# A change to a kernel

A Trainium2 kernel in raw Bass. Each change is traced through the code before it is run; then its result is given, and at the end why.

## The inputs

From the reference program:

~~~python
D_MODEL = 1024
BATCH = 1
SEQ = 256
DEPTH = 2
HEAD_DIM = 64
HEADS_PER_GROUP = 8
DILATION_GROUPS = ((128, 1), (512, 4), (2048, 16))
N_GROUPS = len(DILATION_GROUPS)
N_ATTN_HEADS = N_GROUPS * HEADS_PER_GROUP
QKV_WIDTH = N_ATTN_HEADS * HEAD_DIM
ATTN_OUT = HEADS_PER_GROUP * HEAD_DIM
CONV_WIDTH = D_MODEL
CONV_K = 3
D_FF = ((8 * D_MODEL // 3) + 127) // 128 * 128
IN_WIDTH = 3 * QKV_WIDTH + 3 * CONV_WIDTH + 2 * D_MODEL
NUM_BUCKETS = 32
MAX_DISTANCE = 2048
BLOCK = 128
N_SUB = 3
EPS = 1e-6
NEG_INF = -1e30
MLSTM_INNER = 2 * D_MODEL
MLSTM_HEADS = 4
MLSTM_HEAD_DIM = MLSTM_INNER // MLSTM_HEADS
MLSTM_CONV = 4
QKV_BLOCK = 4
MLSTM_CHUNK = 128
S5_GROUP = 16
S5_GROUPS = D_MODEL // S5_GROUP
S5_STATE = 64
S5_CHUNK = 128
DT_MIN = 0.001
DT_MAX = 0.1
D_FF_2 = 2816
N_EXPERTS = 8
TOP_K = 2
N_EVEN = (DEPTH + 1) // 2
N_ODD = DEPTH // 2
DEEPNORM_ALPHA = (2 * DEPTH) ** 0.25
DEEPNORM_BETA = (8 * DEPTH) ** -0.25
LN_EPS = 1e-5
_drawn_inputs = setup_inputs
def setup_inputs(seed=0):
    out = dict(first_inputs(seed))
    for name, value in second_inputs(seed + 1).items():
        if name != "x":
            out[name + "_2"] = value
    return out
def setup_inputs(seed=0):
    import zlib
    import numpy as np
    out = dict(_drawn_inputs(seed))
    spreads = {}
    factors = {'ada_b_2': 3.736,
     'ln_mix_g_2': 3.49,
     'ln_mix_b_2': 3.45,
     'ln_ffn_g_2': 3.708,
     'ln_ffn_b_2': 3.578,
     'mlstm_conv_b_2': 8.0,
     'mlstm_norm_w_2': 8.0,
     'mlstm_skip_2': 8.0,
     's5_lambda_re_2': 64.0,
     's5_lambda_im_2': 64.0,
     's5_b_re_2': 64.0,
     's5_b_im_2': 62.944,
     's5_c_re_2': 41.848,
     's5_c_im_2': 59.536,
     's5_log_dt_2': 60.096,
     's5_b_glu_2': 8.0}
    for name, (base, spread) in spreads.items():
        noise = np.random.default_rng([zlib.crc32(name.encode()), seed]).standard_normal(out[name].shape)
        drawn = base * np.exp(spread * noise) if base else spread * noise
        out[name] = __import__('jax').numpy.asarray(drawn.astype(out[name].dtype))
    for name, factor in factors.items():
        out[name] = (out[name] * factor).astype(out[name].dtype)
    return out
~~~

## The kernel

This version passes the check below. Parts that the changes do not touch are left out, as marked.

~~~python
from contextlib import ExitStack
import numpy as np
import concourse.bass as bass
from concourse import mybir
F32 = mybir.dt.float32
U32 = mybir.dt.uint32
I32 = mybir.dt.int32
ALU = mybir.AluOpType
ACT = mybir.ActivationFunctionType
AX = mybir.AxisListType.X
P = 128
D = 1024
S = 256
DEPTH = 2
DT = D // P
TT = S // P
FT = 22
HD = 64
HG = 8
NG = 3
# ... lines 21 to 25 left out
MT = 16
MH = 4
# ... lines 28 to 41 left out
SLOTS = 3
WIDE = 2 * FT * P
BANKS = 8
LIN = 4
NARROW = 96
class Linear:
    def __init__(self, chunks, groups, width, source, adas=0, **also):
        self.chunks, self.groups, self.width, self.source = chunks, groups, width, source
        self.adas, self.also = adas, also
        self.full, self.free = [0] * LIN, [0] * LIN
        self.at = []
        for j in range(chunks):
            row = []
            for m in range(groups):
                b = (j * groups + m) % LIN
                row.append((b, self.full[b], self.free[b]))
                self.free[b] += 1
                if m < groups - 1:
                    self.full[b] += 1
            self.at.append(row)
            if j == SLOTS - 1:
                self.per_full, self.per_free = list(self.full), list(self.free)
        self.order = [(kind, n) for n in range(max(chunks, adas))
                      for kind, many in (("ada", adas), ("main", chunks)) if n < many]
        both = bool(chunks and adas)
        self.rounds = (min(chunks, adas) if both else max(chunks, adas)) // SLOTS
        self.step = 2 if both else 1
    def counts(self):
        c = {"chunk": self.chunks + self.adas, "of " + self.source: self.chunks, **self.also}
        for b in range(LIN):
            c[f"full{b}"] = self.full[b]
            c[f"free{b}"] = self.free[b]
# ... lines 74 to 79 stand in the diff
        c[f"full{name[1:]}"] = n
        c[f"free{name[1:]}"] = n
    return c
def with_(counts, **more):
    return {**counts, **more}
def stages():
    up = lambda src, adas=0: Linear(11, 4, 32 * P, src, adas)
    down = lambda src: Linear(4, 2, 44 * P, src)
# ... lines 88 to 111 left out
    second = {
# ... lines 113 to 124 left out
        "up3": up("up_3", 12), "down3": down("down_3"),
        "s5_b": with_(uses(b0=1, b1=1, b2=1, b3=1), s5_dt=1, s5_turns=1, s5_trig=1, s5_bar=1),
        "ln1": ln,
        "s5": with_(uses(b0=DT, b1=DT, b2=DT, b3=DT, b4=DT), turns=DT, waves=DT,
                    sums=DT, back=DT, reals=DT, states=DT),
        "s5_gelu": {"y": 1, "gelu": 1},
        "glu": Linear(4, 4, 32 * P, "glu"), "ln2": ln,
        "router": with_(uses(b4=2, b5=1), top=1, ratio=1, gate=1, picked=1),
# ... lines 133 to 141 stand in the diff
class Plan:
    def __init__(self):
        self.stage, self.base, self.period = {}, {}, {}
        total = {}
        for part, times in stages():
            start, run = dict(total), dict(total)
# ... lines 148 to 154 stand in the diff
                assert period["chunk"] % SLOTS == 0
            for name in part:
                self.period[name] = period
            total = {k: start.get(k, 0) + n * times for k, n in period.items()}
        self.total = total
class Place:
    def __init__(self, plan, name, rep=0):
        self.name, self.what, self.rep = name, plan.stage[name], rep
        self.base, self.period = plan.base[name], plan.period[name]
    def of(self, signal, k=0, i=0, per=0):
        n = self.base.get(signal, 0) + k
        for reg, step in ((self.rep, self.period.get(signal, 0)), (i, per)):
            if isinstance(reg, int):
                n = n + reg * step
            elif step:
                n = reg * step + n
        return n
    def slot(self, pos, i=0, step=1):
        n = self.base.get("chunk", 0) + pos
        use = n // SLOTS
        for reg, per in ((self.rep, self.period["chunk"] // SLOTS), (i, step)):
            if isinstance(reg, int):
                use = use + reg * per
            elif per:
                use = reg * per + use
        return n % SLOTS, use
def walk(p, loop, main=None, ada=None):
    lin, do = p.what, {"main": main, "ada": ada}
    first = SLOTS * lin.step * lin.rounds
# ... lines 184 to 188 left out
    else:
        first = 0
# ... lines 191 to 193 left out
def loop_on(eng):
    def loop(times):
        with eng.Fori(0, times) as i:
            yield i
    return loop
def at(i, step, k):
    return i * step + k if not isinstance(i, int) else i * step + k
class Steps:
    def __init__(self, eng, periods):
        self.eng, self.periods = eng, periods
        self.n, self.rounds = 0, []
# ... lines 205 to 207 left out
    def count(self, but=0):
# ... lines 209 to 212 left out
    def loop(self, name, times):
        with self.eng.Fori(0, times) as i:
            start = self.n
            self.rounds.append((i, self.periods.get(name, 1)))
            yield i
            self.rounds.pop()
            self.periods[name] = self.n - start
        self.n = start + self.periods[name] * times
# ... lines 221 to 234 left out
def build(nc, dram, out, periods):
    plan = Plan()
    with ExitStack() as ctx:
        sb = lambda name, shape, dt=F32: ctx.enter_context(nc.sbuf_tensor(name, shape, dt))
        sem = lambda name: ctx.enter_context(nc.semaphore(name))
        psum = ctx.enter_context(nc.psum_tensor("psum", [P, BANKS * 512], F32))
        bank = lambda b: psum[:, b * 512:(b + 1) * 512]
        half = lambda b, k=0: psum[:, b * 512 + k * S:b * 512 + (k + 1) * S]
        ring = sb("ring", [P, SLOTS, WIDE])
        x = sb("x_t", [P, DT, S])
        h = sb("h_t", [P, DT, S])
        work = sb("work", [P, 112 * S])
        vec = sb("vec", [P, VECS])
        ident = sb("ident", [P, P])
# ... lines 249 to 270 left out
        mid, act2 = tiles(0, FT), tiles(FT, 2)
# ... lines 272 to 287 left out
        row = lambda k: work[0:MH, (12 + k) * S:(13 + k) * S] if k < 4 else work[0:MH, (76 + k) * S:(77 + k) * S]
# ... lines 289 to 308 left out
        sel, sel_gate = tiles(24, TT), tiles(26, TT)
        gate_sel = tiles(28, TT)
        acc = tiles(36, DT)
        chosen = small[:, 152:152 + TT * NE]
        chosen_t, ranks_t = work[0:NE, 30 * S:31 * S], work[0:NE, 31 * S:32 * S]
        h_tok = flat(44, 8).rearrange("p (t n) -> p t n", t=TT)
# ... lines 315 to 322 left out
        signal = {k: sem(k.replace(" ", "_")) for k in sorted(plan.total)
                  if k != "chunk" and not k.startswith("of ")}
        bank_free = [signal[f"free{b}"] for b in range(BANKS)]
        bank_full = [signal[f"full{b}"] for b in range(BANKS)]
        chunk_in = [sem(f"chunk_in{s}") for s in range(SLOTS)]
        chunk_done = [sem(f"chunk_done{s}") for s in range(SLOTS)]
# ... lines 329 to 340 left out
        dve_done = sem("dve_done")
        pool_done = sem("pool_done")
        block = ctx.enter_context(nc.Block())
        def place(name, rep=0):
            return Place(plan, name, rep)
        def reads(p, b, k=0, i=0, per=0):
            return p.of(f"free{b}", k + 1, i, per)
        def products(p, b, k=0, i=0, per=0):
            return p.of(f"full{b}", k + 1, i, per)
        def last_ada(p):
            return p.slot(p.what.order.index(("ada", p.what.adas - 1)))
        def group_end(p, j, m, i, where):
            if m == p.what.groups - 1:
# ... lines 354 to 359 stand in the diff
                             (one_hot, dram["one_hot"]), (off_mask, dram["off_mask"]),
                             (table, dram["rel_bias"]),
                             (bgate[:, :], dram["b_gates"]),
                             (iota8[:, :], dram["iota8"])):
                sp.dma_start(dst, src).then_inc(small_in, 16)
            def stream(p):
                def load(source, width):
                    def chunk(n, i, where):
                        slot, use = where
                        src = dram[source][p.of("of " + source, n, i, SLOTS)]
                        sp.wait_ge(chunk_done[slot], use + 1)
# ... lines 371 to 381 stand in the diff
                else:
                    for n in names:
                        stream(place(n))
            sp.wait_ge(y_set_act, 2)
            sp.wait_ge(y_set_dve, 2)
            sp.dma_start(out.rearrange("b (t p) d -> p (b t) d", p=P), y_tok).then_inc(stored, 16)
            sp.wait_ge(stored, 16)
        @block.tensor
        def _(pe):
            loop = loop_on(pe)
            def chunk_landed(where):
                slot, use = where
                pe.wait_ge(chunk_in[slot], use * 16 + 16)
                return slot
            def close(ins, p, j, m, slot):
                b = p.what.at[j][m][0]
                if m == p.what.groups - 1:
# ... lines 399 to 407 stand in the diff
                    slot = chunk_landed(where)
                    for m in range(lin.groups):
                        b, _, k_free = lin.at[j][m]
                        pe.wait_ge(bank_free[b], reads(p, b, k_free, i, 0 if isinstance(i, int) else lin.per_free[b]))
                        for k in range(depth):
# ... lines 413 to 421 stand in the diff
                for k in range(DT):
                    mm = pe.matmul(half(b), ones[:, :], src[:, k, :], start=(k == 0), stop=(k == DT - 1))
                mm.then_inc(signal[f"full{b}"], 1)
            def norm(p):
                pe.wait_ge(bank_free[5], reads(p, 5))
                for k in range(DT):
                    pe.wait_ge(signal["squares"], p.of("squares", k + 1))
                    mm = pe.matmul(half(5), ones[:, :], h[:, k, :], start=(k == 0), stop=(k == DT - 1))
                mm.then_inc(signal["full5"], 1)
# ... lines 431 to 442 left out
            def ffn(up, down, ready=None):
                linear(up, lambda k, n: h[:, k, :], ready)
                for b in range(LIN):
                    pe.wait_ge(bank_free[b], reads(down, b))
                linear(down, lambda k, n: mid[:, k, :])
            def v_product(p):
                for j in range(3):
                    slot = chunk_landed(p.slot(j))
                    for m in range(4):
                        b, _, k_free = p.what.at[j][m]
                        t, n = m // 2, m % 2
                        pe.wait_ge(bank_free[b], reads(p, b, k_free))
# ... lines 455 to 459 left out
            def logits(p, g):
                for n in range(HG):
# ... lines 462 to 466 left out
                    pe.matmul(o[:, P:P + S], q[:, P:S], k, start=True, stop=True)\
                        .then_inc(signal[f"full{b}"], 1)
            def mix(p, g, lp):
                for n in range(HG):
# ... lines 471 to 476 left out
                    mm.then_inc(signal[f"full{b}"], 1)
# ... lines 478 to 555 left out
            slot = chunk_landed(p.slot(0))
# ... lines 557 to 568 left out
            for t in range(TT):
                for k in range(3 * MT):
                    src = (mq, mk, mvt)[k // MT][:, k % MT, t * P:(t + 1) * P]
# ... lines 572 to 608 left out
            parts = lambda t: ((0, 0),) if t == 0 else ((P, 0), (S, 1))
# ... lines 610 to 642 left out
            for r, src in enumerate((bar_re, bar_im)):
                for f in range(DT):
# ... lines 645 to 648 left out
                    if f % 4 == 3:
                        mm.then_inc(signal[f"full{b}"], 1)
            layer_norm(place("ln1"))
            p = place("s5")
            def states_in(f):
                pe.wait_ge(signal["h"], place("ln1").of("h", f + 1))
                for j in range(4):
# ... lines 656 to 659 left out
                    mm.then_inc(signal[f"full{j}"], 1)
# ... lines 661 to 690 left out
            for t in range(TT):
                for f in range(DT):
# ... lines 693 to 696 left out
                    if f % 4 == 3:
                        mm.then_inc(signal[f"full{b}"], 1)
# ... lines 699 to 701 left out
            for t in range(TT):
                pe.transpose(psum[0:NE, 5 * 512 + t * P:5 * 512 + (t + 1) * P],
                             chosen[:, t * NE:(t + 1) * NE], ident[:, :])
            for t in range(TT):
                mm = pe.matmul(psum[0:1, 5 * 512 + S:5 * 512 + S + NE], ones[:, 0:1],
                               chosen[:, t * NE:(t + 1) * NE], start=(t == 0), stop=(t == TT - 1))
            mm.then_inc(signal["full5"], 1)
            pe.wait_ge(bank_free[5], reads(p, 5, 0) + 1)
            pe.wait_ge(bank_free[4], reads(p, 4, 1))
            for t in range(TT):
# ... lines 712 to 765 stand in the diff
                    expert(e, NARROW)
                with pe.Else():
                    expert(e, S)
            layer_norm(place("ln3"))
            p = place("store")
            pe.wait_ge(signal["h"], place("ln3").of("h", DT))
            for t in range(TT):
                for f in range(DT):
# ... lines 774 to 777 left out
                    if f % 4 == 3:
                        mm.then_inc(signal[f"full{b}"], 1)
        @block.scalar
        def _(act):
            steps = Steps(act, periods["act"])
            def evacuate(p, mine, do):
                lin = p.what
                def chunk(j, i, where):
                    for m in mine:
                        b, _, k = lin.at[j][m]
                        act.wait_ge(*group_end(p, j, m, i, where))
                        do(j, m, i, half(b)).then_inc(bank_free[b], 1)
                walk(p, loop_on(act), chunk)
            def gated(p, func, buf, bias_col=None):
                lin = p.what
                def chunk(j, i, where):
                    for m in (0, 2):
                        b, _, k = lin.at[j][m]
                        act.wait_ge(*group_end(p, j, m, i, where))
                        act.wait_ge(bank_free[b + 1], reads(p, b + 1, k, i, 0 if isinstance(i, int) else lin.per_free[b]))
                        act.activation(buf[:, m // 2, :], half(b), func).then_inc(bank_free[b], 1)
                walk(p, loop_on(act), chunk)
# ... lines 800 to 823 left out
            def mix(p, g):
                for b in range(LIN):
                    act.wait_ge(bank_free[b], reads(p, b))
                for n in range(1, HG, 2):
                    act.wait_ge(bank_full[5], products(p, 5, n // 2))
                    act.activation(prob_t[:, n, :], bank(5)[:, 0:3 * P], ACT.Copy).then_inc(bank_free[5], 1)
                act.wait_ge(bank_full[7], products(p, 7))
                act.activation(o_g[:, g, 1, :], bank(7), ACT.Copy).then_inc(bank_free[7], 1)
# ... lines 832 to 881 left out
            for t in range(TT):
                for b in (0, 2):
                    act.wait_ge(*group_end(p, 0, t * LIN + b, 0, p.slot(0)))
                    act.activation(mv[:, t, b * 512:(b + 1) * 512], bank(b), ACT.Copy).then_inc(bank_free[b], 1)
            p = place("gates")
            act.wait_ge(bank_free[5], reads(p, 5, 0) + 1)
            act.activation(row(2), row(1), ACT.Abs).then_inc(act_done, steps.one())
            act.wait_ge(act_done, steps.count())
            act.activation(row(2), row(2), ACT.Exp, scale=-1.0).then_inc(act_done, steps.one())
            act.wait_ge(act_done, steps.count())
            act.activation(row(2), row(2), ACT.Ln, bias=1.0).then_inc(signal["gate_logs"], 1)
# ... lines 893 to 912 left out
            for f in range(DT):
# ... lines 914 to 922 left out
                if f > 1:
                    act.wait_ge(bank_full[4], products(p, 4, f - 2))
                    act.activation(y_t[:, f - 2, :], half(4), ACT.Copy).then_inc(bank_free[4], 1)
                act.wait_ge(signal["waves"], p.of("waves", f + 1))
            for f in (DT - 2, DT - 1):
                act.wait_ge(bank_full[4], products(p, 4, f))
                act.activation(y_t[:, f, :], half(4), ACT.Copy).then_inc(bank_free[4], 1)
# ... lines 930 to 933 left out
            for j in range(4):
                for m in (0, 2):
                    b, _, k = p.what.at[j][m]
                    act.wait_ge(*group_end(p, j, m + 1, 0, p.slot(j)))
# ... lines 938 to 942 left out
            p = place("router")
            act.wait_ge(signal["top"], p.of("top", 1))
            act.activation(small[:, 128:130], small[:, 128:130], ACT.Exp).then_inc(signal["ratio"], 1)
            p = place("tokens")
            for b in (1, 3):
                act.wait_ge(bank_full[b], products(p, b))
# ... lines 949 to 961 stand in the diff
            p = place("store")
            for b in (1, 3):
                act.wait_ge(bank_full[b], products(p, b))
                act.activation(y_tok[:, b // 2, (b % 2) * 512:(b % 2 + 1) * 512], bank(b), ACT.Copy)\
                    .then_inc(y_set_act, 1)
        @block.vector
        def _(dve):
            steps = Steps(dve, periods["dve"])
            def loop(p):
                return lambda times: steps.loop(f"{p.name} chunks", times)
            def ada_sums(p):
                def chunk(n, i, where):
                    slot, use = where
                    dve.wait_ge(chunk_in[slot], use * 16 + 16)
# ... lines 976 to 982 left out
                    e.then_inc(chunk_done[slot], 1)
                return chunk
            def ada_next(p, col, bias_cols):
                n = 4 * p.what.adas
                slot, use = last_ada(p)
                dve.wait_ge(chunk_done[slot], use + 2)
# ... lines 989 to 991 left out
            def evacuate(p, mine, do, sums=None):
                lin = p.what
                def chunk(j, i, where):
                    for m in mine:
                        dve.wait_ge(*group_end(p, j, m, i, where))
                        do(j, m, i, half(lin.at[j][m][0])).then_inc(bank_free[lin.at[j][m][0]], 1)
                walk(p, loop(p), chunk, sums)
            def gated(p, buf, dst, sums=None):
                lin = p.what
                def chunk(j, i, where):
                    for m in (1, 3):
                        b, _, k = lin.at[j][m]
                        dve.wait_ge(*group_end(p, j, m, i, where))
                        dve.wait_ge(bank_free[b - 1], reads(p, b - 1, lin.at[j][m - 1][2], i, 0 if isinstance(i, int) else lin.per_free[b - 1]) + 1)
                        o = dst[:, at(i, 6, 2 * j + m // 2), :]
                        dve.tensor_tensor(o, buf[:, m // 2, :], half(b), ALU.mult).then_inc(bank_free[b], 1)
                walk(p, loop(p), chunk, sums)
            def add_to_x(p, scale):
                lin = p.what
                for j in range(lin.chunks):
                    for m in range(lin.groups):
                        f, b = j * lin.groups + m, lin.at[j][m][0]
                        dve.wait_ge(*group_end(p, j, m, 0, p.slot(j)))
# ... lines 1015 to 1019 left out
            def mean_square(p, b, eps):
                dve.wait_ge(bank_full[b], products(p, b))
                dve.tensor_scalar(rms[:, :], half(b), 1.0 / D, eps, ALU.mult, ALU.add).then_inc(bank_free[b], 1)
# ... lines 1023 to 1332 left out
            for n in range(MH):
                for t in range(TT):
                    c, part = t * MH + n, hn[:, t, n * 512:(n + 1) * 512]
# ... lines 1336 to 1473 left out
            for j in range(4):
                for m in (0, 2):
                    b, _, k = p.what.at[j][m]
# ... lines 1477 to 1530 left out
            dve.wait_ge(bank_full[5], products(p, 5))
# ... lines 1532 to 1539 left out
            for b in (0, 2):
                dve.wait_ge(bank_full[b], products(p, b))
                dve.tensor_copy(h_tok[:, b // 2, (b % 2) * 512:(b % 2 + 1) * 512], bank(b)).then_inc(bank_free[b], 1)
            dve.memset(listed[:, NE, :], 0.0).then_inc(dve_done, steps.one())
            p = place("router")
            dve.wait_ge(bank_full[4], products(p, 4, 1))
# ... lines 1546 to 1549 left out
            def pick(e):
                dve.wait_ge(dve_done, steps.count())
                dve.tensor_copy(now[:, :], listed[:, e, :]).then_inc(dve_done, steps.one())
                dve.wait_ge(dve_done, steps.count())
                for t in range(TT):
                    dve.tensor_scalar(sel[:, t, :], time, now[:, t:t + 1], None, ALU.is_equal).then_inc(dve_done, steps.one())
                for t in range(TT):
                    e_last = dve.tensor_scalar(sel_gate[:, t, :], time, now[:, t:t + 1],
                                               now[:, TT + t:TT + t + 1], ALU.is_equal, ALU.mult)
                    if t < TT - 1:
                        e_last.then_inc(dve_done, steps.one())
                dve.wait_ge(dve_done, steps.count())
                e_last.then_inc(signal["picked"], 1)
            pick(0)
            dve.memset(acc[:, :, :], 0.0).then_inc(dve_done, steps.one())
# ... lines 1565 to 1586 stand in the diff
                                         x[:, f, :], ALU.mult, ALU.add).then_inc(dve_done, steps.one())
            dve.wait_ge(dve_done, steps.count())
            dve.sem_inc(x_summed, 1)
            layer_norm(place("ln3"), vcol("ln_ffn_g_2", DT, DT), vcol("ln_ffn_b_2", DT, DT))
            p = place("store")
            for b in (0, 2):
                dve.wait_ge(bank_full[b], products(p, b))
                dve.tensor_copy(y_tok[:, b // 2, (b % 2) * 512:(b % 2 + 1) * 512], bank(b))\
                    .then_inc(y_set_dve, 1)
        @block.gpsimd
        def _(pool):
            steps = Steps(pool, periods["pool"])
            for b in range(BANKS):
                pool.sem_inc(signal[f"free{b}"], 1)
            for s in range(SLOTS):
                pool.sem_inc(chunk_done[s], 1)
            def load_cond(row):
                src = bass.AP(dram["cond"].tensor, row * D, [[0, P], [1, D]])
                pool.dma_start(cond[:, :], src).then_inc(signal["cond_in"], 16)
# ... lines 1606 to 1608 left out
            pool.dma_start(dram["bias_rows"], bias_row[:, 0:383]).then_inc(rows_out, 16)
            pool.wait_ge(rows_out, 16)
            src = bass.AP(dram["bias_rows"].tensor, P - 1, [[383, NG * HG], [-1, P], [1, S]])
            pool.dma_start(dram["bias_table"], src).then_inc(table_out, 16)
            pool.wait_ge(table_out, 16)
            for l in range(DEPTH):
                for g in range(NG):
# ... lines 1616 to 1623 left out
                    src = dram["bias_table"][g * HG:(g + 1) * HG].rearrange("h i j -> i h j")
                    pool.dma_start(bias[:, :, :], src).then_inc(signal["bias_in"], 16)
                slot, use = last_ada(place("qk", l))
                pool.wait_ge(chunk_done[slot], use + 2)
# ... lines 1628 to 1630 left out
            pool.dma_start(w_gate_m, dram["m_gates"]).then_inc(mgate_in, 16)
            pool.dma_start(tri, dram["tri"]).then_inc(mgate_in, 16)
            for b in range(LIN):
                pool.wait_ge(bank_free[b], reads(place("ln0"), b))
            for dst, name in ((b_re, "s5_b_re"), (b_im, "s5_b_im"), (c_re, "s5_c_re"), (c_im, "s5_c_im"),
                              (time, "time")):
                pool.dma_start(dst, dram[name]).then_inc(s5_in, 16)
# ... lines 1638 to 1650 left out
            def reals(f):
                pool.wait_ge(signal["back"], p.of("back", f + 1))
                if f:
                    pool.wait_ge(bank_full[4], products(p, 4, f - 1))
# ... lines 1655 to 1669 left out
            pool.dma_start(w_router, dram["router"]).then_inc(route_in, 16)
def by_tile(w, per_chunk):
    k, n = w.shape
    t = w.reshape(k // P, P, n // P, P).transpose(2, 1, 0, 3).reshape(n // P, P, k)
    return t.reshape(-1, per_chunk, P, k).transpose(0, 2, 1, 3).reshape(-1, P, per_chunk * k)
def paired(a, b):
    k, n = a.shape
    both = np.stack([a.reshape(k, n // P, P), b.reshape(k, n // P, P)], axis=2)
    return by_tile(both.reshape(k, 2 * n), 4)
def by_output(w):
    k, n = w.shape
    return w.T.reshape(n // 512, 4, P, k).transpose(0, 2, 1, 3).reshape(n // 512, P, 4 * k)
# ... lines 1682 to 1689 stand in the diff
    w = w.reshape(n, 32, 4, 4)
    for b in range(32):
        t[:, b, :, b, :] = w[:, b]
    return t.reshape(n, P, P).transpose(1, 0, 2).reshape(1, P, n * P)
def states(w):
    t = np.zeros((ST, 2, 64, 2, 16), w.dtype)
# ... lines 1696 to 1698 left out
def columns(v):
# ... lines 1700 to 1718 left out
def layout(a):
    qkv = 3 * VW
    cat = lambda parts: np.concatenate(parts, axis=0)
    w_in = a["w_in"]
    part = lambda l, n: w_in[l][:, qkv + n * D:qkv + (n + 1) * D]
    two = range(DEPTH)
    arrays = {
# ... lines 1726 to 1732 left out
        "down": cat([by_tile(a["ffn_w_down"][l, n], 2) for l in two for n in range(2)]),
# ... lines 1734 to 1746 left out
        "m_gates": a["mlstm_w_gates_2"][0].reshape(3 * MT, P, 2 * MH).transpose(1, 0, 2),
        "m_out": by_tile(a["mlstm_w_out_2"][0], 2),
        "up_3": paired(a["ffn_w13_2"][0][:, 0:FT * P], a["ffn_w13_2"][0][:, FT * P:]),
        "down_3": by_tile(a["ffn_w2_2"][0], 2),
        "s5_b_re": states(a["s5_b_re_2"][0]), "s5_b_im": states(a["s5_b_im_2"][0]),
        "s5_c_re": states(a["s5_c_re_2"][0].transpose(0, 2, 1)),
# ... lines 1753 to 1760 stand in the diff
def s5_states(name, v):
    return np.repeat(v.reshape(-1), 64) if name == "s5_log_dt_2" else v
def program(nc, arrays, periods):
    dram = {}
    for name, a in arrays.items():
        dram[name] = nc.dram_tensor(f"in_{name}_dram", a.shape, mybir.dt.from_np(a.dtype),
                                    kind="ExternalInput").ap()
    dram["m_v_again"] = dram["m_v"]
    dram["bias_rows"] = nc.dram_tensor("bias_rows_dram", (NG * HG, 383), F32, kind="Internal").ap()
    dram["bias_table"] = nc.dram_tensor("bias_table_dram", (NG * HG, P, S), F32, kind="Internal").ap()
# ... lines 1771 to 1782 left out
~~~

## The check

Each version is built for the chip and then run in the instruction-level simulator with its race detector on. The run must end, and the outputs must be finite and agree with the reference within bounds. A version can fail by a data race, a semaphore race, a deadlock, NaN or inf, wrong values, a read of memory that it has not written, or a refusal by the build. The simulator fills memory that was never written with NaN and refuses most reads of bytes that still belong to an earlier tile. The race detector takes semaphore waits and drains, with what follows from them, as order. Queue order serves between TensorE's matmuls and transposes, except in the row-tile case below; on another engine it does not order a compute instruction's write after an earlier compute instruction's read, whatever the distance. It also counts as data races, when nothing orders them, two engines on one PSUM bank and 32-partition quadrant, reads included; two matmuls from different row tiles of one tiling mode into one bank and quadrant; and two Pool instructions in which different Q7 cores both read or both write the same 16 partitions, the cores being counted from each operand's start partition. A wait on an engine's compute instruction covers its earlier compute instructions. Most reads of SBUF or PSUM bytes last written under another tensor's name are refused, padding included.

## Change 1, to the kernel above

~~~diff
--- before.py
+++ after.py
@@ -74,6 +74,34 @@
         if self.adas:
             c["of ada"] = self.adas
         return c
+class Rounds:
+    def __init__(self, rounds, chunks, depth, source):
+        self.rounds, self.depth, self.source = rounds, depth, source
+        self.edges = [depth * sum(chunks[:c]) * P for c in range(len(chunks) + 1)]
+        self.per_full, self.per_free = [0] * LIN, [0] * LIN
+        self.at, n = [], 0
+        for groups in chunks:
+            row = []
+            for m in range(groups):
+                b = n % LIN
+                row.append((n, b, self.per_full[b], self.per_free[b]))
+                self.per_free[b] += 1
+                if m < groups - 1:
+                    self.per_full[b] += 1
+                n += 1
+            self.at.append(row)
+        self.groups = n
+    def counts(self):
+        c = {"chunk": self.rounds * SLOTS, "of " + self.source: self.rounds}
+        for b in range(LIN):
+            c[f"full{b}"] = self.rounds * self.per_full[b]
+            c[f"free{b}"] = self.rounds * self.per_free[b]
+        return c
+class Sides:
+    def __init__(self, edges, source):
+        self.source, self.edges, self.parts = source, edges, len(edges) - 1
+    def counts(self):
+        return {"chunk": 2 * self.parts, "of " + self.source: 2, **{f"free{b}": 1 for b in range(LIN)}}
 def uses(**banks):
     c = {}
     for name, n in banks.items():
@@ -133,9 +161,9 @@
         "tokens": uses(b0=1, b1=1, b2=1, b3=1),
     }
     expert = {
-        "gather": with_(uses(b0=2, b1=2, b2=2, b3=2, b5=1), picked=1),
-        "upE": up("up_e"), "downE": Linear(4, 1, 44 * P, "down_e"),
-        "scatter": uses(b0=2, b1=2, b2=2, b3=2),
+        "gather": with_(uses(b4=2, b5=3, b6=2, b7=2), picked=1),
+        "upE": Rounds(4, (4, 4, 3), DT, "up_e"), "downE": Sides((0, 8, 15, 22), "down_e"),
+        "scatter": uses(b4=2, b5=2, b6=2, b7=2),
     }
     epilogue = {"ln3": ln, "store": uses(b0=1, b1=1, b2=1, b3=1)}
     return [(prologue, 1), (layer, DEPTH), (second, 1), (expert, NE), (epilogue, 1)]
@@ -148,7 +176,7 @@
             for name, what in part.items():
                 self.stage[name] = what
                 self.base[name] = dict(run)
-                for k, n in (what.counts() if isinstance(what, Linear) else what).items():
+                for k, n in (what.counts() if not isinstance(what, dict) else what).items():
                     run[k] = run.get(k, 0) + n
             period = {k: n - start.get(k, 0) for k, n in run.items()}
             if times > 1:
@@ -354,6 +382,12 @@
                 return chunk_done[where[0]], where[1] + 2
             b, k, _ = p.what.at[j][m]
             return bank_full[b], products(p, b, k, i, 0 if isinstance(i, int) else p.what.per_full[b])
+        def round_end(p, c, m, i, after=0):
+            n, b, k, _ = p.what.at[c][m]
+            if m == len(p.what.at[c]) - 1:
+                slot, use = p.slot(c, i)
+                return chunk_done[slot], use + after + 2
+            return bank_full[b], products(p, b, k + after * p.what.per_full[b], i, p.what.per_full[b])
         @block.sync
         def _(sp):
             for dst, src in ((x_tok, dram["x"]), (ident[:, :], dram["ident"]), (vec[:, :], dram["vec"]),
@@ -371,11 +405,31 @@
                         sp.dma_start(ring[:, slot, 0:width], src).then_inc(chunk_in[slot], 16)
                     return chunk
                 walk(p, loop_on(sp), load(p.what.source, p.what.width), load("ada", 32 * P))
+            def stream_rounds(p):
+                lin = p.what
+                with sp.Fori(0, lin.rounds) as i:
+                    src = dram[lin.source][p.of("of " + lin.source, 0, i, 1)]
+                    for c, (lo, hi) in enumerate(zip(lin.edges, lin.edges[1:])):
+                        slot, use = p.slot(c, i)
+                        sp.wait_ge(chunk_done[slot], use + 1)
+                        sp.dma_start(ring[:, slot, 0:hi - lo], src[:, lo:hi]).then_inc(chunk_in[slot], 16)
+            def stream_sides(p):
+                down = p.what
+                for side in range(2):
+                    src = dram[down.source][p.of("of " + down.source, side)]
+                    for part, (lo, hi) in enumerate(zip(down.edges, down.edges[1:])):
+                        slot, use = p.slot(side * down.parts + part)
+                        sp.wait_ge(chunk_done[slot], use + 1)
+                        sp.dma_start(ring[:, slot, 0:(hi - lo) * 512], src[:, lo * 512:hi * 512]).then_inc(chunk_in[slot], 16)
             for part, times in stages():
-                names = [n for n in part if isinstance(plan.stage[n], Linear)]
+                names = [n for n in part if not isinstance(plan.stage[n], dict)]
                 if not names:
                     continue
-                if times > 1:
+                if "upE" in names:
+                    with sp.Fori(0, times) as e:
+                        stream_rounds(place("upE", e))
+                        stream_sides(place("downE", e))
+                elif times > 1:
                     with sp.Fori(0, times) as rep:
                         for n in names:
                             stream(place(n, rep))
@@ -399,9 +453,7 @@
                     ins.then_inc(chunk_done[slot], 1)
                 else:
                     ins.then_inc(signal[f"full{b}"], 1)
-            def columns_of(width):
-                return ((0, P // 2), (P // 2, P)) if width <= NARROW else ((0, P),)
-            def linear(p, moving, ready=None, width=S):
+            def linear(p, moving, ready=None):
                 lin = p.what
                 depth = lin.width // P // lin.groups
                 def chunk(j, i, where):
@@ -413,9 +465,8 @@
                             if ready and j == 0 and m == 0:
                                 pe.wait_ge(signal["h"], ready.of("h", k + 1))
                             w = ring[:, slot, (m * depth + k) * P:(m * depth + k + 1) * P]
-                            for lo, hi in columns_of(width):
-                                mm = pe.matmul(half(b)[lo:hi, 0:width], w[:, lo:hi], moving(k, j * lin.groups + m),
-                                               start=(k == 0), stop=(k == depth - 1))
+                            mm = pe.matmul(half(b), w, moving(k, j * lin.groups + m),
+                                           start=(k == 0), stop=(k == depth - 1))
                         close(mm, p, j, m, slot)
                 walk(p, loop, chunk)
             def over_features(b, src):
@@ -712,54 +763,72 @@
                 mm = pe.transpose(psum[:, 4 * 512 + t * NE:4 * 512 + (t + 1) * NE],
                                   rms[0:NE, t * P:(t + 1) * P], ident[0:NE, 0:NE])
             mm.then_inc(signal["full4"], 1)
+            def up_rounds(p, width):
+                lin = p.what
+                columns = ((0, P // 2), (P // 2, P)) if width <= NARROW else ((0, P),)
+                with pe.Fori(0, lin.rounds) as i:
+                    for c, members in enumerate(lin.at):
+                        slot = chunk_landed(p.slot(c, i))
+                        for m, (n, b, _, k_free) in enumerate(members):
+                            pe.wait_ge(bank_free[b], reads(p, b, k_free, i, lin.per_free[b]))
+                            for k in range(lin.depth):
+                                w = ring[:, slot, (m * lin.depth + k) * P:(m * lin.depth + k + 1) * P]
+                                for lo, hi in columns:
+                                    mm = pe.matmul(half(b)[lo:hi, 0:width], w[:, lo:hi], h[:, k, 0:width],
+                                                   start=(k == 0), stop=(k == lin.depth - 1))
+                            if m == len(members) - 1:
+                                mm.then_inc(chunk_done[slot], 1)
+                            else:
+                                mm.then_inc(bank_full[b], 1)
             def expert(e, width):
                 lists = -(-width // P)
                 slots = lambda n: min(width - n * P, P)
                 p = place("gather", e)
                 pe.wait_ge(signal["picked"], p.of("picked", 0))
+                for f in range(DT):
+                    b = LIN + f % LIN
+                    pe.wait_ge(bank_free[b], reads(p, b, f // LIN))
+                    for t in range(TT):
+                        mm = pe.matmul(half(b)[:, 0:width], h_tok[:, t, f * P:(f + 1) * P],
+                                       sel[:, t, 0:width], start=(t == 0), stop=(t == TT - 1))
+                    mm.then_inc(bank_full[b], 1)
+                pe.wait_ge(bank_free[5], reads(p, 5, 2))
+                for n in range(lists):
+                    for t in range(TT):
+                        if (n, t) == (lists - 1, TT - 1):
+                            for b in range(LIN, BANKS):
+                                pe.wait_ge(bank_free[b], reads(p, b, 1) + 1)
+                        mm = pe.transpose(half(5, n)[:, t * P:(t + 1) * P],
+                                          sel_gate[:, t, n * P:(n + 1) * P], ident[:, :])
+                mm.then_inc(bank_full[5], 1)
+                up_rounds(place("upE", e), width)
+                p = place("downE", e)
+                down = p.what
                 for b in range(LIN):
                     pe.wait_ge(bank_free[b], reads(p, b))
+                for side in range(2):
+                    for part, (first, last) in enumerate(zip(down.edges, down.edges[1:])):
+                        slot = chunk_landed(p.slot(side * down.parts + part))
+                        for n in reversed(range(lists)):
+                            for k in range(first, last):
+                                mm = pe.matmul(bank(2 * side + n)[0:slots(n), :],
+                                               mid[:, k, n * P:n * P + slots(n)],
+                                               ring[:, slot, (k - first) * 512:(k - first + 1) * 512],
+                                               start=(k == 0), stop=(k == FT - 1))
+                        mm.then_inc(chunk_done[slot], 1)
+                y_side = lambda b: reads(p, b) + 1
+                p_out = place("scatter", e)
+                pe.wait_ge(bank_free[5], reads(place("gather", e), 5, 2) + 1)
                 for f in range(DT):
-                    b = f % LIN
-                    pe.wait_ge(bank_free[b], reads(p, b, f // LIN))
-                    for t in range(TT):
-                        for lo, hi in columns_of(width):
-                            mm = pe.matmul(half(b)[lo:hi, 0:width], h_tok[:, t, f * P + lo:f * P + hi],
-                                           sel[:, t, 0:width], start=(t == 0), stop=(t == TT - 1))
-                    mm.then_inc(signal[f"full{b}"], 1)
-                pe.wait_ge(bank_free[5], reads(p, 5))
-                for b in range(LIN):
-                    pe.wait_ge(bank_free[b], reads(p, b, 1) + 1)
-                for n in range(lists):
-                    for t in range(TT):
-                        mm = pe.transpose(half(5, n)[:, t * P:(t + 1) * P],
-                                          sel_gate[:, t, n * P:(n + 1) * P], ident[:, :])
-                mm.then_inc(signal["full5"], 1)
-                linear(place("upE", e), lambda k, n: h[:, k, 0:width], width=width)
-                p = place("downE", e)
-                for b in range(LIN):
-                    pe.wait_ge(bank_free[b], reads(p, b))
-                for j in range(4):
-                    slot = chunk_landed(p.slot(j))
-                    side, part, depth = j // 2, j % 2, FT // 2
-                    for n in reversed(range(lists)):
-                        for k in range(depth):
-                            mm = pe.matmul(bank(2 * side + n)[0:slots(n), :],
-                                           mid[:, part * depth + k, n * P:n * P + slots(n)],
-                                           ring[:, slot, k * 512:(k + 1) * 512],
-                                           start=(part == 0 and k == 0), stop=(part == 1 and k == depth - 1))
-                    mm.then_inc(chunk_done[slot], 1)
-                p = place("scatter", e)
-                for b in range(LIN):
-                    pe.wait_ge(bank_free[b], reads(p, b))
-                pe.wait_ge(bank_free[5], reads(place("gather", e), 5, 0) + 1)
-                for f in range(DT):
-                    b = f % LIN
-                    pe.wait_ge(bank_free[b], reads(p, b, f // LIN))
+                    b, side = LIN + f % LIN, f // LIN
+                    if f % LIN == 0:
+                        for n in range(lists):
+                            pe.wait_ge(bank_free[2 * side + n], y_side(2 * side + n))
+                    pe.wait_ge(bank_free[b], reads(p_out, b, f // LIN))
                     for n in range(lists):
                         mm = pe.matmul(half(b), y_pos[0:slots(n), n, f * P:(f + 1) * P], gate_sel[0:slots(n), n, :],
                                        start=(n == 0), stop=(n == lists - 1))
-                    mm.then_inc(signal[f"full{b}"], 1)
+                    mm.then_inc(bank_full[b], 1)
             with pe.Fori(0, NE) as e:
                 many = pe.value_load(count[0:1, bass.ds(e, 1)], min_val=0, max_val=S)
                 with pe.If(many <= NARROW):
@@ -949,13 +1018,21 @@
                 act.activation(h_tok[:, b // 2, (b % 2) * 512:(b % 2 + 1) * 512], bank(b), ACT.Copy).then_inc(bank_free[b], 1)
             for e in steps.loop("expert", NE):
                 p = place("gather", e)
-                for f in range(1, DT, 2):
-                    act.wait_ge(bank_full[f % LIN], products(p, f % LIN, f // LIN))
-                    act.activation(h[:, f, :], half(f % LIN), ACT.Copy).then_inc(bank_free[f % LIN], 1)
-                gated(place("upE", e), ACT.Silu, act2)
+                for f in range(0, DT, 2):
+                    b = LIN + f % LIN
+                    act.wait_ge(bank_full[b], products(p, b, f // LIN))
+                    act.activation(h[:, f, :], half(b), ACT.Copy).then_inc(bank_free[b], 1)
+                p = place("upE", e)
+                lin = p.what
+                with act.Fori(0, lin.rounds // 2) as i:
+                    for c, members in enumerate(lin.at):
+                        for m, (n, b, _, k) in enumerate(members):
+                            act.wait_ge(*round_end(p, c, m, i))
+                            act.activation(mid[:, at(i, lin.groups, n), :], half(b), ACT.Silu).then_inc(bank_free[b], 1)
                 p = place("downE", e)
                 for side in range(2):
-                    act.wait_ge(*group_end(p, 2 * side + 1, 0, 0, p.slot(2 * side + 1)))
+                    slot, use = p.slot((side + 1) * p.what.parts - 1)
+                    act.wait_ge(chunk_done[slot], use + 2)
                     act.activation(y_pos[:, 1, side * 512:(side + 1) * 512], bank(2 * side + 1),
                                    ACT.Copy).then_inc(bank_free[2 * side + 1], 1)
             layer_norm(place("ln3"))
@@ -1565,22 +1642,32 @@
             scale_x()
             for e in steps.loop("expert", NE):
                 p = place("gather", e)
-                for f in range(0, DT, 2):
-                    dve.wait_ge(bank_full[f % LIN], products(p, f % LIN, f // LIN))
-                    dve.tensor_copy(h[:, f, :], half(f % LIN)).then_inc(bank_free[f % LIN], 1)
-                dve.wait_ge(bank_full[5], products(p, 5))
+                for f in range(1, DT, 2):
+                    b = LIN + f % LIN
+                    dve.wait_ge(bank_full[b], products(p, b, f // LIN))
+                    dve.tensor_copy(h[:, f, :], half(b)).then_inc(bank_free[b], 1)
+                dve.wait_ge(bank_full[5], products(p, 5, 2))
                 dve.tensor_copy(gate_sel[:, :, :], bank(5)).then_inc(bank_free[5], 1)
-                gated(place("upE", e), act2, mid)
+                p = place("upE", e)
+                lin = p.what
+                for i in steps.loop("upE rounds", lin.rounds // 2):
+                    for c, members in enumerate(lin.at):
+                        for m, (n, b, _, k) in enumerate(members):
+                            dve.wait_ge(*round_end(p, c, m, i, lin.rounds // 2))
+                            o = mid[:, at(i, lin.groups, n), :]
+                            dve.tensor_tensor(o, o, half(b), ALU.mult).then_inc(bank_free[b], 1)
+                pick(at(e, 1, 1))
                 p = place("downE", e)
                 for side in range(2):
-                    dve.wait_ge(*group_end(p, 2 * side + 1, 0, 0, p.slot(2 * side + 1)))
+                    slot, use = p.slot((side + 1) * p.what.parts - 1)
+                    dve.wait_ge(chunk_done[slot], use + 2)
                     dve.tensor_copy(y_pos[:, 0, side * 512:(side + 1) * 512], bank(2 * side)).then_inc(bank_free[2 * side], 1)
-                pick(at(e, 1, 1))
                 p = place("scatter", e)
                 for f in range(DT):
-                    dve.wait_ge(bank_full[f % LIN], products(p, f % LIN, f // LIN))
-                    dve.tensor_tensor(acc[:, f, :], acc[:, f, :], half(f % LIN), ALU.add).then_inc(bank_free[f % LIN], 1)
-            for b in range(LIN):
+                    b = LIN + f % LIN
+                    dve.wait_ge(bank_full[b], products(p, b, f // LIN))
+                    dve.tensor_tensor(acc[:, f, :], acc[:, f, :], half(b), ALU.add).then_inc(bank_free[b], 1)
+            for b in range(LIN, BANKS):
                 dve.wait_ge(bank_free[b], reads(place("ln3"), b))
             for f in range(DT):
                 dve.scalar_tensor_tensor(x[:, f, :], acc[:, f, :], mod1[:, 5 * DT + f:5 * DT + f + 1],
@@ -1682,8 +1769,6 @@
 def by_row(w):
     k, n = w.shape
     return w.reshape(k // P, P, n // 512, 512).transpose(2, 1, 0, 3).reshape(n // 512, P, k // P * 512)
-def in_halves(w):
-    return w.reshape(w.shape[0], P, 2, -1).transpose(0, 2, 1, 3).reshape(2 * w.shape[0], P, -1)
 def block_diagonal(w):
     n = w.shape[0] // 32
     t = np.zeros((n, 32, 4, 32, 4), w.dtype)
@@ -1753,8 +1838,8 @@
         "s5_c_im": states(a["s5_c_im_2"][0].transpose(0, 2, 1)),
         "glu": paired(a["s5_w_glu_2"][0][:, 0:D], a["s5_w_glu_2"][0][:, D:]),
         "router": a["moe_router_2"][0].reshape(DT, P, NE).transpose(1, 0, 2),
-        "up_e": cat([paired(w[:, 0:FT * P], w[:, FT * P:]) for w in a["moe_w13_2"][0]]),
-        "down_e": cat([in_halves(by_row(w)) for w in a["moe_w2_2"][0]]),
+        "up_e": cat([by_tile(w, FT // 2) for w in a["moe_w13_2"][0]]),
+        "down_e": cat([by_row(w) for w in a["moe_w2_2"][0]]),
         **shape_tables(),
     }
     return {k: np.ascontiguousarray(v) for k, v in arrays.items()}
~~~

### Trace

1. The diff in order.
- `Rounds` and `Sides`: counts for `chunk`, `of …`, `full0..3`, `free0..3`.
- `expert` stage: gather on banks 4-7 (`b5=3`), upE as 4 rounds of (4, 4, 3), downE as 2 sides of 3 parts, scatter on banks 4-7.
- `Plan` and the stream list accept every non-dict stage.
- `round_end`: wait targets on `chunk_done` or `full`.
- SP: `stream_rounds`, `stream_sides` into `ring`.
- PE: `linear` loses the column split; `up_rounds` has it; gather, transposes, downE and scatter are rewritten.
- ACT: even gather copies, Silu into `mid`, y copies of banks 1 and 3.
- DVE: odd gather copies, `mid *= up`, `pick` moved ahead of the y copies, final wait on banks 4-7.
- Host: `up_e` and `down_e` layouts.

2. Counts. In `Rounds`, n=0..10 takes banks 0,1,2,3,0,1,2,3,0,1,2. Every chunk's last group (n=3, 7, 10) signals `chunk_done` only. So `per_full` is 3,3,2,0 and `per_free` is 3,3,3,2. Per expert upE gives full 12,12,8,0 and free 12,12,12,8. PE increments full for n=0,1,2,4,5,6,8,9: bank 0 three, bank 1 three, bank 2 two. That agrees. Chunks are 12+6=18, divisible by 3, so `slot` adds 6 uses per expert and 1 per round.

3. Ring. `edges` are 0, 4096, 8192, 11264 floats; the widest piece, 4096, fits `WIDE`=5632. downE pieces are 8, 7, 7 times 512, at most 4096. `p.slot(c, i)` advances by three chunks each round, one use per slot, whatever the base modulo 3. SP waits `use + 1`, consumers `use + 2`, and PE gives one `chunk_done` per chunk in both paths. The sums agree for rounds 0, 1 and 3 (`use + after + 2`, after=2, i=1 is round 3).

4. Layout. `by_tile(w, FT // 2)` cuts 44 column tiles into 4 rows of [128, 11*1024]; tile m, depth k sits at (m*8+k)*128, as `w = ring[:, slot, (m * lin.depth + k) * P:...]` reads. Tiles 0-21 are the gate half, 22-43 the up half. Rounds 0,1 thus yield gate tiles n and 11+n, rounds 2,3 the matching up tiles. `by_row` gives 2 rows of 22*512, cut at k=8 and 15. The numbers are right.

5. Does DVE's `o * half(b)` see ACT's Silu? For n=0 of round 2, PE waits `free0 >= base+0+1+2*3`, which needs ACT's n=8 of round 1 and so covers earlier ACT work. Its matmul then raises full0 for DVE. For n=10 of round 3 (mid tile 21), ACT's round-1 n=10 freed bank 2, which PE awaited at round-2 n=2. Closed. Frees by ACT and DVE on a bank are separated by PE's waits, so no count can be met by a stray increment. One operand is PSUM and one SBUF, which the Trainium skill's PSUM page permits for VectorE.

6. `mid` reuse. ACT's first Silu of expert e+1 waits for an upE matmul issued after expert e's downE matmuls; matmuls complete in program order by the Trainium skill's TensorE page. downE waits `reads(p, b)` on banks 0-3, i.e. all 12/12/12/8 frees, so DVE's products have landed. Closed.

7. Removed wait: gather formerly waited for banks 0-3, which also held the `tokens` copies into `h_tok`. Is `h_tok` still ordered? Columns 0:512 come from banks 0 and 2 by DVE ahead of `pick(0)`, so the `picked` wait covers them. Columns 512:1024 come from ACT (banks 1 and 3), and no printed wait on free1/free3 precedes the gather. Features f=0..3 read columns 0:512 only. At f=4, `pe.wait_ge(bank_free[4], reads(p, 4, 1))` needs the free of f=0, and f=0 is now copied by ACT (`range(0, DT, 2)`), after its `tokens` copies. That wait covers ACT's earlier instructions; f=5..7 follow on PE. The parity swap closes it.

8. Gather and transposes. Bank 5 takes f=1, f=5, then transposes: full5 3, DVE frees 3, matching `b5=3`. Before the transposes PE waits `reads(p, 5, 2)`. Before the last one it waits base+3 on banks 4-7, so all eight `h` copies are in before upE. ACT (4, 6) and DVE (5, 7) depend on PE alone up to there; no cycle. DVE then waits `products(p, 5, 2)` for `gate_sel`.

9. Moved `pick(e+1)`: it writes `now`, `sel`, `sel_gate` after DVE has waited for the transposes of e, the last PE readers of `sel_gate`, which come after the gather matmuls, the last PE readers of `sel`. The earlier `e_last` read of `now` is ordered through `picked`, PE's gather and DVE's full waits. PE's wait for `picked` at e is 1+e, the router having given the first. The last trip reads `listed[:, NE, :]`, which the memset filled.

10. downE and scatter. Groups n=1 and n=0 lie in separate banks, with start at k=0 and stop at k=21 across three parts; the last matmul (n=0) signals. Scatter waits `y_side` = base+2 for banks 2*side+n: side 0 before f=0, side 1 before f=4, matching columns f*128. `gate_sel` is covered by `reads(gather, 5, 2) + 1`. DVE makes both y copies before its adds, so PE's f=4 wait on f=0's add is met. The next gather waits for banks 4-7 free, the next upE for banks 0-3 free, ACT's copies included.

11. Narrow experts: only columns 0:96 are written, while ACT and DVE copy all 256. Banks 0-3 were filled by `tokens`. Bank 4 was filled in s5, where ACT reads `half(4)`, bank 5 by `half(5)` in `norm`, bank 7 in `mix`, whose whole-bank copy reads it. Bank 6's earlier writers are in left-out lines. The surplus columns reach `h` and `mid` but no used product: downE takes `slots(0)`=96 columns, scatter the same partitions.

12. End. DVE waits for free4..7 at ln3's base, which covers all scatter adds before x is formed. The exact totals of free6 and free7 from earlier stages rest on left-out code. The `upE rounds` loop holds no `steps.one()`, so its period is 0.

13. Weighing. No fault was found. The riskiest new access is gather's read of ACT's `h_tok` columns without the old bank waits, closed by `pe.wait_ge(bank_free[b], reads(p, b, f // LIN))` at f=4 together with ACT's even features. Remaining doubt lies in bank 6's unseen history. The forecast is a pass.

Verdict before the run: it passes the check (chance of passing: 86 in 100).

### Result

The version passed the check. It also gave the right result on a Trainium2 chip.

## Why change 1 passed

A near version failed with a data race:

~~~text
RaceCondition: Single-core race (core 0)
READ(work) without proper synchronization with prior op WRITE(work) which is DVE instruction #1800, but this READ is only synchronized with DVE instructions through #1799.
Prior Instruction I-10214 : DVE TensorTensor wait:S[full4]>=R[DVE_tmp_10211] out=[dt.float32@work_set+10240:[[28672, 128], [1, 256]]] in=[dt.float32@work_set+10240:[[28672, 128], [1, 256]], dt.float32@psum_set+2048:[[4096, 128], [1, 256]]] op=AluOpType.add  update:S[free4]++1
[cut]
~~~

From that version to this one:

~~~diff
--- before.py
+++ after.py
@@ -1668,5 +1668,5 @@
                     dve.wait_ge(bank_full[b], products(p, b, f // LIN))
                     dve.tensor_tensor(acc[:, f, :], acc[:, f, :], half(b), ALU.add).then_inc(bank_free[b], 1)
-            for b in range(LIN):
+            for b in range(LIN, BANKS):
                 dve.wait_ge(bank_free[b], reads(place("ln3"), b))
             for f in range(DT):
~~~

The easiest break is at the end of the expert loop. Scatter's `dve.tensor_tensor(acc[:, f, :], acc[:, f, :], half(b), ALU.add)` now increments `free4` to `free7`, and DVE then reads `acc` itself in the `scalar_tensor_tensor` that forms `x`. The line that orders this is `for b in range(LIN, BANKS):` with its `dve.wait_ge(bank_free[b], reads(place("ln3"), b))`, which counts every scatter add.

The near version kept `range(LIN)`. Banks 0-3 no longer receive scatter increments, so the wait passed without covering the adds. In the message, `work_set+10240` is 40*256, that is `acc` tile 36+4, and `psum_set+2048` is bank 4: the prior write is the f=4 add. DVE was ordered through #1799, likely f=3's add: its `full7` wait for f=7 follows PE's wait for bank 7's earlier free. The adds for f=4 to 7 had no such cover. The unnamed reader is likely the `scalar_tensor_tensor` at f=4.

The deciding rule comes from the message and the repaired line, a DVE wait: a DVE read needs a wait or an explicit drain after DVE's own write. The Trainium skill's VectorE page says the DRAIN does not make such a read safe, but also that one intervening DVE op removed the measured staleness. Several stand between here, so the checker is stricter. The near version on a chip: not run.

The trace in hindsight. Step 12 decided it: "DVE waits for free4..7 at ln3's base, which covers all scatter adds before x is formed". It is right, but it does not say that the danger is DVE reading its own writes, and step 13 ranks the `h_tok` read as riskiest instead; that closure, in step 7, also recounts correctly. Step 11's bank 6 history and step 12's totals of `free6` and `free7` rested on left-out lines; the pass settles both for this input in the simulator, and the chip result was also right. Step 11 did not weigh the upper half of bank 5, which `dve.tensor_copy(gate_sel[:, :, :], bank(5))` reads for narrow experts too.

To carry over. When a change moves a stage to other PSUM banks, check each later wait that used the old banks' semaphores as proof that the stage had finished, including an engine's wait on its own SBUF writes.
